# A change to a kernel

A Trainium2 kernel in Tile. Each change is traced through the code before it is run; then its result is given, and at the end why.

## The inputs

From the reference program:

~~~python
D_MODEL = 1024
BATCH = 1
SEQ = 1024
DEPTH = 2
GRID_W = 64
CTX_LEN = 256
N_MIXERS = 4
EPS = 1e-6
ROPE_THETA = 10000.0
Q_BLOCK = 128
FNET_GROUPS = 8
FNET_GROUP_DIM = D_MODEL // FNET_GROUPS
DIFF_HEAD_DIM = 64
DIFF_HEADS = D_MODEL // (2 * DIFF_HEAD_DIM)
HGRN_EXPAND = 128
HGRN_HEADS = D_MODEL // HGRN_EXPAND
HGRN_HEAD_V = D_MODEL // HGRN_HEADS
HGRN_FORGET_DIM = HGRN_HEADS * HGRN_EXPAND
HGRN_CHUNK = 64
GQA_HEAD_DIM = 128
GQA_Q_HEADS = D_MODEL // GQA_HEAD_DIM
GQA_KV_HEADS = 2
GQA_GROUP = GQA_Q_HEADS // GQA_KV_HEADS
D_FF = -(-8 * D_MODEL // (3 * 256)) * 256
N_FNET_LAYERS = len(range(0, DEPTH, N_MIXERS))
N_DIFF_LAYERS = len(range(1, DEPTH, N_MIXERS))
N_HGRN_LAYERS = len(range(2, DEPTH, N_MIXERS))
N_GQA_LAYERS = len(range(3, DEPTH, N_MIXERS))
kernel_name = 'hybrid_interleaved_dit_trunk'
_drawn_inputs = setup_inputs
def setup_inputs(seed: int = 0) -> dict:
    key = jax.random.key(seed)
    ks = iter(jax.random.split(key, 32))
    D = D_MODEL
    def nrm(shape, scale):
        return jax.random.normal(next(ks), shape, jnp.float32) * scale
    def gain(shape):
        return 1.0 + nrm(shape, 0.05)
    return {
        'x': nrm((BATCH, SEQ, D), 1.0),
        'c': nrm((BATCH, D), 1.0),
        'ctx': nrm((BATCH, CTX_LEN, D), 1.0),
        'c_ctx': nrm((D,), 1.0),
        'w_ada': nrm((DEPTH, D, 6 * D), 0.5 * D ** -0.5),
        'b_ada': nrm((DEPTH, 6 * D), 0.02),
        'norm_gain': gain((DEPTH, 2, D)),
        'ffn_w_in': nrm((DEPTH, D, 2 * D_FF), D ** -0.5),
        'ffn_w_out': nrm((DEPTH, D_FF, D), D_FF ** -0.5),
        'fnet_w_out': nrm((N_FNET_LAYERS, D, D), D ** -0.5),
        'fnet_b_out': nrm((N_FNET_LAYERS, D), 0.02),
        'diff_w_in': nrm((N_DIFF_LAYERS, D, 3 * D), D ** -0.5),
        'diff_q_gain': gain((N_DIFF_LAYERS, 2, DIFF_HEAD_DIM)),
        'diff_k_gain': gain((N_DIFF_LAYERS, 2, DIFF_HEAD_DIM)),
        'diff_lambda': nrm((N_DIFF_LAYERS, 4, DIFF_HEAD_DIM), 0.1),
        'diff_subln_gain': gain((N_DIFF_LAYERS, 2 * DIFF_HEAD_DIM)),
        'diff_w_out': nrm((N_DIFF_LAYERS, D, D), D ** -0.5),
        'hgrn_w_in': nrm((N_HGRN_LAYERS, D, 5 * D), D ** -0.5),
        'hgrn_lower_bound': nrm((2, DEPTH, HGRN_FORGET_DIM), 1.0),
        'hgrn_norm_gain': gain((N_HGRN_LAYERS, HGRN_HEAD_V)),
        'hgrn_w_out': nrm((N_HGRN_LAYERS, D, D), D ** -0.5),
        'gqa_w_in': nrm((N_GQA_LAYERS, D, (GQA_Q_HEADS + 2 * GQA_KV_HEADS) * GQA_HEAD_DIM), D ** -0.5),
        'gqa_q_gain': gain((N_GQA_LAYERS, GQA_HEAD_DIM)),
        'gqa_k_gain': gain((N_GQA_LAYERS, GQA_HEAD_DIM)),
        'gqa_w_out': nrm((N_GQA_LAYERS, D, D), D ** -0.5),
    }
def setup_inputs(seed=0):
    import zlib
    import numpy as np
    out = dict(_drawn_inputs(seed))
    spreads = {}
    factors = {'fnet_b_out': 8.0,
     'diff_q_gain': 8.0,
     'diff_k_gain': 8.0,
     'diff_lambda': 4.231,
     'diff_subln_gain': 5.649}
    for name, (base, spread) in spreads.items():
        noise = np.random.default_rng([zlib.crc32(name.encode()), seed]).standard_normal(out[name].shape)
        drawn = base * np.exp(spread * noise) if base else spread * noise
        out[name] = __import__('jax').numpy.asarray(drawn.astype(out[name].dtype))
    for name, factor in factors.items():
        out[name] = (out[name] * factor).astype(out[name].dtype)
    return out
~~~

## The kernel

This version passes the check below. Parts that the changes do not touch are left out, as marked.

~~~python
import math
from contextlib import ExitStack
import numpy as np
import concourse.bass as bass
import concourse.tile as tile
from concourse import mybir
from concourse.masks import make_identity
F32 = mybir.dt.float32
F32R = mybir.dt.float32r
BF16 = mybir.dt.bfloat16
I32 = mybir.dt.int32
AF = mybir.ActivationFunctionType
ALU = mybir.AluOpType
AX = mybir.AxisListType
PSUM = bass.MemoryType.PSUM
DRAM = bass.MemoryType.DRAM
P = 128
D = 1024
NC = D // P
L = 1024
LC = 256
T = L + LC
# ... lines 23 to 28 left out
TGS = [(0, 512, 0), (512, 512, 0), (1024, 256, 1)]
def trunk(tc, a, dbg=None, stop=99):
    nc = tc.nc
    V, S, G, PE = nc.vector, nc.scalar, nc.gpsimd, nc.tensor
    es = ExitStack()
    cst = es.enter_context(tc.tile_pool(name="cst", bufs=1))
    dram = es.enter_context(tc.tile_pool(name="scratch", bufs=1, space=DRAM))
    def r32(ap):
        return ap.bitcast(F32)
    def mm3(out, wh, wl, mh, ml, start, stop):
        PE.matmul(out, wh, mh, start=start, stop=False)
        PE.matmul(out, wh, ml, start=False, stop=False)
        PE.matmul(out, wl, mh, start=False, stop=stop)
    def split(hl, src, lo_eng=None):
        S.activation(out=hl[:, 0], in_=src, func=AF.Copy)
        (lo_eng or V).tensor_tensor(out=hl[:, 1], in0=src, in1=r32(hl[:, 0]), op=ALU.subtract)
    def rsqrt_ops(y, v, t, steps=3):
        yi = y.bitcast(I32)
        V.tensor_scalar(yi, v.bitcast(I32), 1, None, op0=ALU.logical_shift_right)
        yield
        V.tensor_scalar(yi, yi, -1, 0x5F3759DF, op0=ALU.mult, op1=ALU.add)
        yield
        for _ in range(steps):
            V.tensor_tensor(out=t, in0=y, in1=y, op=ALU.mult)
            yield
            V.scalar_tensor_tensor(out=t, in0=t, scalar=-0.5, in1=v, op0=ALU.mult, op1=ALU.mult)
            yield
            V.scalar_tensor_tensor(out=y, in0=t, scalar=1.5, in1=y, op0=ALU.add, op1=ALU.mult)
            yield
    def run(*gens):
        gens = list(gens)
        while gens:
            for g in list(gens):
                try:
                    next(g)
# ... lines 64 to 67 left out
    pend = []
    def later(n, fn):
        pend.append([n, fn])
    def tick(n=1):
        for _ in range(n):
            due = []
            for p in pend:
                p[0] -= 1
                if p[0] <= 0:
                    due.append(p)
            for p in due:
                pend.remove(p)
                p[1]()
    def flush():
        while pend:
            tick()
    ident = cst.tile([P, P], F32, name="ident")
    make_identity(nc, ident)
    identr = cst.tile([P, P], F32R, name="identr")
    V.tensor_copy(identr, ident)
    ones = cst.tile([P, P], F32, name="ones")
    V.memset(ones, 1.0)
    main = ExitStack()
    ps = main.enter_context(tc.tile_pool(name="ps", bufs=8, space=PSUM, reuse_waits="tile"))
    wp = main.enter_context(tc.tile_pool(name="wp", bufs=8))
    sp = main.enter_context(tc.tile_pool(name="sp", bufs=4))
    up = main.enter_context(tc.tile_pool(name="up", bufs=1))
    turn = [0]
    def unit(k, dtype=F32R):
        return up.tile([P, 2, 512], dtype, name=f"un{k}", bufs=1)
    def bank():
# ... lines 99 to 105 stand in the diff
    def u2():
        return up.tile([P, 2, 256], F32R, name="u2", bufs=10)
    def s2():
        return sp.tile([P, 512], F32, name="s2", bufs=4)
    def whl():
        return wp.tile([P, 2, 512], F32R, name="whl", bufs=8)
    def wbig(name):
        return wp.tile([P, 1024], F32, name=name, tag="whl", bufs=8)
    def wload(src, lo_eng=None):
        raw = wp.tile([P, 512], F32, name="raw", bufs=3)
        if len(src.shape) == 3:
            nc.sync.dma_start(raw.rearrange("p (a b) -> p a b", a=src.shape[1]), src)
# ... lines 118 to 120 left out
        split(w, raw, lo_eng)
# ... lines 122 to 125 left out
    fm = ph1.enter_context(tc.tile_pool(name="fm", bufs=1, side="right"))
    mo = fm.tile([P, 2, 4, 512], F32R, name="mo")
    me = fm.tile([P, 2, 2, 512], F32R, name="me")
    mc = fm.tile([P, 2, 2, 256], F32R, name="mc")
    cs = cst.tile([P, 2, P], F32, name="cs")
    PAIRS = (0, 2, 1, 3)
    xs_ = {}
    for n, i in enumerate(PAIRS):
# ... lines 134 to 136 left out
        G.dma_start(mo[:, :, i], a["dfto"][:, i * P:(i + 1) * P, :].rearrange("s p k -> p s k"))
        if n % 2:
            j = n // 2
            G.dma_start(me[:, :, j], a["dfte"][:, j * P:(j + 1) * P, :].rearrange("s p k -> p s k"))
    rows1 = fm.tile([112, P], F32, name="rows1")
    rows2 = fm.tile([41, P], F32, name="rows2")
# ... lines 143 to 149 left out
    cond = cst.tile([P, NC, 2], F32, name="cond")
    bada = [vec[:, 16:64], vec[:, 64:112]]
    gain = [[vec[:, 112 + 16 * l + 8 * m:120 + 16 * l + 8 * m] for m in range(2)] for l in range(2)]
    fnet_b = vec[:, 144:152]
    subln = vec[:, 152:153]
    mods = [cst.tile([P, 2, 48], F32, name=f"mods{l}") for l in range(2)]
    def vectors():
        pv = bank()
        PE.transpose(out=pv[:, 0:112], in_=rows1, identity=ident[:112, :112])
        PE.transpose(out=pv[:, 112:153], in_=rows2, identity=ident[:41, :41])
        V.tensor_copy(vec, pv[:, 0:153])
        S.activation(out=cond[:, :, 0], in_=vec[:, 0:8], func=AF.Silu)
        S.activation(out=cond[:, :, 1], in_=vec[:, 8:16], func=AF.Silu)
    def ada_pe(l, half):
        pp = bank(), bank()
        n = 0
        for ch in range(NC):
            for q in range(2):
                w = wp.tile([P, 512], F32, name="wada", tag="raw" if n % 5 < 3 else "araw", bufs=3 if n % 5 < 3 else 2)
                n += 1
                c0 = half * 1024 + q * 512
                nc.sync.dma_start(w, a["w_ada"][l, ch * P:(ch + 1) * P, c0:c0 + 512])
                PE.matmul(pp[q][0:2, :], cond[:, ch, :], w, start=ch == 0, stop=ch == NC - 1)
                yield
        ms = [s2() for _ in range(2)]
        for q in range(2):
            V.tensor_copy(ms[q][0:2, :], pp[q][0:2, :])
        yield
        pt = bank()
        for k in range(8):
            PE.transpose(out=pt[:, 2 * k:2 * k + 2], in_=ms[k // 4][0:2, (k % 4) * P:(k % 4 + 1) * P], identity=ident[0:2, 0:2])
        V.tensor_tensor(out=mods[l][:, :, half * 8:half * 8 + 8], in0=pt[:, 0:16].rearrange("p (k c) -> p c k", c=2),
                        in1=bada[l][:, half * 8:half * 8 + 8].unsqueeze(1).broadcast_to([P, 2, 8]), op=ALU.add)
    def ada_steps(l, blk, conds, dve, wbuf=None, abuf=None, ahead=1, lag=2):
        accs = {c: abuf(c) if abuf else wp.tile([P, 512], F32, name=f"acc{c}", bufs=1) for c in conds}
        ws = {}
        def araw(name):
            return wp.tile([P, 512], F32, name=name, tag="araw", bufs=2)
        def load(ch):
            if ch < NC:
# ... lines 190 to 203 stand in the diff
            load(ch + ahead)
            yield None
            w = ws[ch]
            for c in conds:
                sc = cond[:, ch, c:c + 1]
                if ch == 0:
                    S.activation(out=accs[c], in_=w, func=AF.Copy, scale=sc)
                elif c in dve:
                    V.scalar_tensor_tensor(out=accs[c], in0=w, scalar=sc, in1=accs[c], op0=ALU.mult, op1=ALU.add)
                else:
                    pr = araw("prod") if wbuf else w if c == conds[-1] else wp.tile([P, 512], F32, name="prod", bufs=1)
                    S.activation(out=pr, in_=w, func=AF.Copy, scale=sc)
                    G.tensor_tensor(out=accs[c], in0=accs[c], in1=pr, op=ALU.add)
        if abuf:
# ... lines 218 to 222 left out
    def ada_chain(l, blks, dve=(), done=None):
        late = []
        def finish():
            blk, fin = late.pop()
            fin()
            if done:
                done(blk)
        for blk, conds, *kw in blks:
            n = 0
            for fin in ada_steps(l, blk, conds, dve, **(kw[0] if kw else {})):
                if fin:
                    late.append((blk, fin))
                    break
                n += 1
                if late and n == 5:
                    finish()
                yield True
            else:
                if done:
                    done(blk)
        while late:
            for _ in range(3):
                yield True
            finish()
    def pump(g, n):
        for _ in range(n):
            if next(g, "end") == "end":
                return
    def mod(l, c, kind):
        return mods[l][:, c, kind * 8:kind * 8 + 8]
    def amul(l, c, which):
        t = cst.tile([P, NC], F32, name=f"amul{l}{c}{which}")
        V.scalar_tensor_tensor(out=t, in0=mod(l, c, 1 + 3 * which), scalar=1.0, in1=gain[l][which],
                               op0=ALU.add, op1=ALU.mult)
        return t
    fds = {dh: [unit(8 * dh + k) for k in range(8)] for dh in range(2)}
    xcs = []
    for i in range(2):
        x = unit(16 + i, F32).rearrange("p s d -> p (s d)")
        nc.sync.dma_start(x, xc[i * P:(i + 1) * P, :])
        xcs.append(x)
        if i == 0:
            G.dma_start(mc, a["dftc"].rearrange("s (i p) k -> p s i k", p=P))
            nc.sync.dma_start(cs, a["dftg"].rearrange("m p k -> p m k"))
# ... lines 267 to 274 left out
    def rstd_ops(nm):
        ss = rs[nm]
        V.tensor_scalar(ss[:, 0], ss[:, 0], 1.0 / D, EPS, op0=ALU.mult, op1=ALU.add)
# ... lines 278 to 280 left out
    def fold(i, dh):
        xa, xb = (xs_[i, h][:, dh * 512:(dh + 1) * 512] for h in range(2))
        r = rs[f"x{i}"][:, 1]
        S.activation(out=xb, in_=xb, func=AF.Copy, scale=r[:, 1:2])
        V.tensor_scalar(xa, xa, r[:, 0:1], None, op0=ALU.mult)
        yield
        f = s2()
        V.tensor_tensor(out=f, in0=xa, in1=xb, op=ALU.subtract)
        yield
        fo[i, dh] = fds[dh][i]
        S.activation(out=fo[i, dh][:, 0], in_=f, func=AF.Copy)
        G.tensor_tensor(out=xa, in0=xa, in1=xb, op=ALU.add)
        yield
        V.tensor_tensor(out=fo[i, dh][:, 1], in0=f, in1=r32(fo[i, dh][:, 0]), op=ALU.subtract)
        yield
        if i >= 2:
# ... lines 297 to 299 left out
            for m, op in enumerate((ALU.add, ALU.subtract)):
                f = s2()
                G.tensor_tensor(out=f, in0=x0, in1=xa, op=op)
                fs.append(f)
            for m in range(2):
                u = fe[m, j, dh] = fds[dh][4 + 2 * j + m]
                S.activation(out=u[:, 0], in_=fs[m], func=AF.Copy)
                V.tensor_tensor(out=u[:, 1], in0=fs[m], in1=r32(u[:, 0]), op=ALU.subtract)
                yield
    uo, ue = {}, {}
    def odd_mm(pt, i, dc):
        u = fo[i, dc // 4]
        dsl = slice((dc % 4) * P, (dc % 4 + 1) * P)
        mm3(pt, u[:, 0, dsl], u[:, 1, dsl], mo[:, 0, i], mo[:, 1, i], i == PAIRS[0], i == PAIRS[-1])
    def even_mm(dc):
        pt = bank()
        dsl = slice((dc % 4) * P, (dc % 4 + 1) * P)
        for m in range(2):
            msl = slice(m * 256, (m + 1) * 256)
            for j in range(2):
                u = fe[m, j, dc // 4]
                mm3(pt[:, msl], u[:, 0, dsl], u[:, 1, dsl], me[:, 0, j, msl], me[:, 1, j, msl], j == 0, j == 1)
        return pt
    def uslot(dc, e):
        return unit((18, 19, 20, 0, 1, 2, 3, 4)[2 * dc + e]) if dc < 4 else whl()
    def even_evac(dc, pt):
        u = ue[dc] = uslot(dc, 1)
        p3 = pt.rearrange("p (m k) -> p m k", m=2)
        hl = [u[:, s].rearrange("p (k m) -> p m k", m=2) for s in range(2)]
        S.activation(out=hl[0], in_=p3, func=AF.Copy)
        V.tensor_tensor(out=hl[1], in0=p3, in1=r32(hl[0]), op=ALU.subtract)
    def odd_evac(dc, pt):
        uo[dc] = uslot(dc, 0)
        split(uo[dc], pt)
    ada_sc = ada_pe(0, 1)
    half = []
    def own_buf(k):
        if not half:
            for u in (2, 3, 4, 16, 17):
# ... lines 339 to 346 stand in the diff
    run(rstd_ops(f"x{PAIRS[0]}"))
    for n, i in enumerate(PAIRS):
        run(fold(i, 0))
        if n == 0:
            pts = {dc: bank() for dc in range(4)}
        if n == 3:
            vectors()
            pump(ada_sc, 16)
        for dc in range(4):
            odd_mm(pts[dc], i, dc)
        if n < 3:
            nx = PAIRS[n + 1]
            squares([xs_[nx, h] for h in range(2)], f"x{nx}")
            run(rstd_ops(f"x{nx}"), fold(i, 1))
        else:
            run(fold(i, 1))
    for dc in range(4):
# ... lines 364 to 370 stand in the diff
            odd_mm(pt, i, dc)
        odd_evac(dc, pt)
        even_evac(dc, even_mm(dc))
        if dc == 4:
            pump(ada_sc, 1)
        if dc == 5:
            pump(ada_sc, 1)
            A1.extend(amul(0, c, 0) for c in range(2))
        if dc == 6:
            squares(xcs, "c")
            run(rstd_ops("c"))
    fc = {}
    for dq in range(4):
        for i in range(2):
            dsl = slice(dq * 256, (dq + 1) * 256)
            hl = fc[i, dq] = u2()
            r = rs["c"][:, 1, i:i + 1]
            S.activation(out=hl[:, 0], in_=xcs[i][:, dsl], func=AF.Copy, scale=r)
            V.scalar_tensor_tensor(out=hl[:, 1], in0=xcs[i][:, dsl], scalar=r, in1=r32(hl[:, 0]),
# ... lines 390 to 395 stand in the diff
            f = fc[i, dc // 2]
# ... lines 397 to 449 stand in the diff
        for j in range(n // P):
            x = wbig("xr")
            nc.sync.dma_start(x, (xc if c else xl)[(0 if c else t0) + j * P:(0 if c else t0) + (j + 1) * P, :])
            xs.append(x)
        return xs
# ... lines 455 to 467 stand in the diff
            while waiting:
                waiting.pop(0)()
    def shift():
        sh = sp.tile([P, NC, 2], F32, name="sh", bufs=1)
        for c in range(2):
            V.tensor_scalar(sh[:, :, c], mod(0, c, 0), 16.0 if c else 32.0, None, op0=ALU.mult)
        pz = bank()
        for k in range(NC):
            PE.matmul(pz[:, 2 * k:2 * k + 2], cs[:, 0], sh[:, k], start=True, stop=True)
        V.tensor_tensor(out=y0, in0=y0, in1=pz[:, 0:16].rearrange("p (k c) -> p c k", c=2), op=ALU.add)
        hl = sp.tile([P, 2, 2, NC], F32R, name="y0hl", bufs=1)
        V.tensor_copy(hl[:, 0], y0)
        V.tensor_tensor(out=hl[:, 1], in0=y0, in1=r32(hl[:, 0]), op=ALU.subtract)
# ... lines 481 to 496 stand in the diff
    XT = xp.tile([P, NC, T], F32, name="XT")
    def xturn(g, xs):
        t0, n, c = TGS[g]
        for k in range(NC):
            pt = bank()
# ... lines 502 to 508 stand in the diff
        for k in range(NC):
            xk = XT[:, k, t0:t0 + n]
            if k == 0:
                S.activation(out=acc, in_=xk, func=AF.Square)
# ... lines 513 to 519 stand in the diff
                PE.matmul(pt[:, 2 * j:2 * j + 2], acc[:, j * P:(j + 1) * P], ones[:, 0:2], start=True, stop=True)
            sm = sp.tile([P, 3, 8], F32, name="sm", bufs=2)
            v, y, t = sm[:, 0, 0:nt], sm[:, 1, 0:nt], sm[:, 2, 0:nt]
            V.tensor_scalar(v, pt[:, 0:2 * nt:2], 1.0 / D, EPS, op0=ALU.mult, op1=ALU.add)
            rsqrt(y, v, t)
            dg = s2()[:, 0:n].rearrange("p (j q) -> p j q", j=nt)
            V.tensor_tensor(out=dg, in0=ident.unsqueeze(1).broadcast_to([P, nt, P]),
                            in1=y.unsqueeze(2).broadcast_to([P, nt, P]), op=ALU.mult)
            later(d2, lambda: apply(dg))
        def apply(dg):
            rb = bank()[:, 0:n]
            PE.matmul(rb, ones, dg.rearrange("p j q -> p (j q)"), start=True, stop=True)
            for k in range(NC):
                tt = s2()[:, 0:n]
                V.scalar_tensor_tensor(out=tt, in0=XT[:, k, t0:t0 + n], scalar=Am[:, k:k + 1], in1=rb,
                                       op0=ALU.mult, op1=ALU.mult)
# ... lines 536 to 581 stand in the diff
        def win(f):
            return [[wload(a["ffn_w_in"][l, h * 512:(h + 1) * 512, c0:c0 + P].rearrange("(k p) n -> p k n", p=P))
                     for h in range(2)] for c0 in (f * P, DFF + f * P)]
        def gate_up(f, wu, gs):
            sil = {}
            for part in range(2):
                for g in gs:
                    n = TGS[g][1]
                    pt = bank()[:, 0:n]
                    for k in range(NC):
                        ksl = slice((k % 4) * P, (k % 4 + 1) * P)
                        w = wu[part][k // 4]
                        mm3(pt, w[:, 0, ksl], w[:, 1, ksl], hs[g][k][:, 0], hs[g][k][:, 1], k == 0, k == NC - 1)
                    if part == 0:
                        sil[g] = s2()[:, 0:n]
                        S.activation(out=sil[g], in_=pt, func=AF.Silu)
                    else:
                        V.tensor_tensor(out=sil[g], in0=pt, in1=sil[g], op=ALU.mult)
                        acts[f, g] = u4a() if n == 512 else u2()
                        split(acts[f, g], sil[g])
                    tick()
        def wout(fs):
            return {(f, h): wload(a["ffn_w_out"][l, f * P:(f + 1) * P, h * 512:(h + 1) * 512]) for h in range(2) for f in fs}
        def down(fs, wo, g):
            t0, n, c = TGS[g]
            for nn in range(NC):
                nsl = slice((nn % 4) * P, (nn % 4 + 1) * P)
                pt = bank()[:, 0:n]
                for f in fs:
                    w = wo[f, nn // 4]
                    mm3(pt, w[:, 0, nsl], w[:, 1, nsl], acts[f, g][:, 0], acts[f, g][:, 1], f == fs[0], f == fs[-1])
                xs = XT[:, nn, t0:t0 + n]
                V.scalar_tensor_tensor(out=xs, in0=pt, scalar=gmod[c][:, nn:nn + 1], in1=xs, op0=ALU.mult, op1=ALU.add)
                if nn % 4 == 3:
                    tick()
        for b, fs in enumerate(blocks[:-2]):
# ... lines 618 to 627 stand in the diff
            per_block(b)
            wo = wout(fs)
            for g in tgs:
                down(fs, wo, g)
        fa, fb = NF - 2, NF - 1
        gate_up(fa, win(fa), tgs)
        per_block(NF // 2 - 1)
        wb = win(fb)
        wo = None
        for g in tgs:
            gate_up(fb, wb, (g,))
            if wo is None:
                wo = wout((fa, fb))
            down((fa, fb), wo, g)
            flush()
            after(g)
    xres = dram.tile([P, NC, L], F32, name="xres")
    h1 = {}
    A3 = {}
    def mods1(blk):
        if blk == 3:
            for c in range(2):
                A3[c] = amul(1, c, 0)
    ada1_ = ada_chain(1, [(blk, (0, 1) if blk < 4 else (0,)) for blk in range(12)], done=mods1)
    def pace(g):
        def step():
# ... lines 654 to 659 stand in the diff
                pass
            pace(ada1_)
    def after0(g):
        t0, n, c = TGS[g]
        if c == 0:
            nc.sync.dma_start(xres[:, :, t0:t0 + n], XT[:, :, t0:t0 + n])
        h1[g] = hunits(g)
        norm_mod(g, A3[c], mod(1, c, 0), h1[g], d1=3, d2=1)
    ffn(0, ORD, hs, [mod(0, c, 5) for c in range(2)], ada1, after0)
    if dbg and "XT0b" in dbg:
        nc.sync.dma_start(dbg["XT0b"], XT)
    kD = dram.tile([2 * H, P, T], F32, name="kD")
    qD = dram.tile([2 * H, P, L], F32, name="qD")
    vD = dram.tile([2, T, D], F32, name="vD")
    def qkv_w(cb):
        return [wload(a["diff_w_in"][0, k * P:(k + 1) * P, cb * 512:(cb + 1) * 512]) for k in range(NC)]
    def qkv_mm(t, ws):
        g, tl = (t // 4, t % 4)
        tsl = slice(tl * P, (tl + 1) * P)
        pt = bank()
        for k in range(NC):
            hk = h1[g][k]
            PE.matmul(pt, hk[:, 0, tsl], ws[k][:, 0], start=k == 0, stop=False)
            PE.matmul(pt, hk[:, 0, tsl], ws[k][:, 1], start=False, stop=False)
            PE.matmul(pt, hk[:, 1, tsl], ws[k][:, 0], start=False, stop=k == NC - 1)
        return pt
    def v_tile(t, cb, ws):
        pt = qkv_mm(t, ws)
        vv = u4()
        split(vv, pt)
        nc.sync.dma_start(vD[:, t * P:(t + 1) * P, (cb - 4) * 512:(cb - 3) * 512].rearrange("s p e -> p s e"), r32(vv))
        tick()
    ws = qkv_w(4)
    for t in (4, 5, 6, 7, 0, 1, 2, 3, 8, 9):
        if t in (0, 8):
            flush()
        v_tile(t, 4, ws)
    flush()
# ... lines 698 to 704 left out
    for j, nm in enumerate(("diff_q_gain", "diff_k_gain")):
        nc.sync.dma_start(gns[:, j, :], a[nm].rearrange("o c d -> o (c d)").broadcast_to([P, P]))
    V.tensor_scalar(gns[:, 0, :], gns[:, 0, :], HD ** -0.5, None, op0=ALU.mult)
    for j in range(2):
        for s in range(2):
            for cc in range(2):
                V.tensor_tensor(out=tabs[:, j, s, :, cc * HD:(cc + 1) * HD], in0=rope[:, s],
                                in1=gns[:, j, cc * HD:(cc + 1) * HD].unsqueeze(1).broadcast_to([P, 8, HD]), op=ALU.mult)
    def q2(nm, bufs=2):
        return qp.tile([P, 512], F32, name=nm, bufs=bufs)
    def qk_tiles(ts, cb, typ, ws):
        n = len(ts)
        sm = sp.tile([P, 3, 16], F32, name="smq", bufs=2)
        pts = []
        for i, t in enumerate(ts):
            pt = qkv_mm(t, ws)
            sq = q2("sq")
            S.activation(out=sq, in_=pt, func=AF.Square)
            V.tensor_reduce(out=sm[:, 0, 8 * i:8 * i + 8], in_=sq.rearrange("p (b d) -> p b d", b=8), axis=AX.X, op=ALU.add)
# ... lines 724 to 747 left out
        def fin(t, hl):
# ... lines 749 to 754 left out
            dst = (qD if typ == 0 else kD)
# ... lines 756 to 775 left out
    pss = ph4.enter_context(tc.tile_pool(name="pss", bufs=2, space=PSUM, reuse_waits="tile"))
# ... lines 777 to 780 left out
    V.tensor_tensor(out=lpp, in0=lp[:, 0:4:2], in1=lp[:, 1:4:2], op=ALU.mult)
    ls = cst.tile([P, 4], F32, name="ls")
    V.tensor_reduce(out=ls[:, 0:2], in_=lpp, axis=AX.X, op=ALU.add)
    S.activation(out=ls[:, 2:4], in_=ls[:, 0:2], func=AF.Exp)
    nlam = cst.tile([P, 1], F32, name="nlam")
    V.tensor_tensor(out=nlam, in0=ls[:, 3:4], in1=ls[:, 2:3], op=ALU.subtract)
# ... lines 787 to 810 left out
    def qk_units(h, qg):
# ... lines 812 to 822 left out
        def unit(j, c):
            jsl = slice(j * P, (j + 1) * P)
            col = lambda i: st[:, i, j:j + 1]
            sc = pss.tile([P, 2, 512], F32, name="sc")
            for bk in range(2):
                scores(sc[:, bk], c, jsl, slice(bk * 512, (bk + 1) * 512))
            if c == 0:
                ct[j] = pst.tile([P, 2, LC], F32, name="ct", bufs=1)
                for cc in range(2):
                    scores(ct[j][:, cc], cc, jsl, slice(L, T))
            e = ap.tile([P, T], F32, name=f"e{c}", bufs=NE[c])
            V.tensor_scalar(e[:, 0:L], sc.rearrange("p a b -> p (a b)"), -1.0, 3.0e38, op0=ALU.mult, op1=ALU.min, accum_out=col(c))
            V.tensor_scalar(e[:, L:T], ct[j][:, c], -1.0, col(c), op0=ALU.mult, op1=ALU.min, accum_out=col(4 + c))
            S.activation(out=e, in_=e, func=AF.Exp, scale=-1.0, bias=col(4 + c), accum_out=col(10 + c))
            es_[c] = e
            if c == 1:
                V.reciprocal(col(12), col(11))
                V.scalar_tensor_tensor(out=col(12), in0=col(12), scalar=nlam, in1=col(10), op0=ALU.mult, op1=ALU.mult)
                if j in POOLM:
                    G.tensor_tensor(out=es_[1], in0=es_[1], in1=col(12).broadcast_to([P, T]), op=ALU.mult)
                else:
                    S.activation(out=es_[1], in_=es_[1], func=AF.Copy, scale=col(12))
                G.tensor_tensor(out=es_[0], in0=es_[0], in1=es_[1], op=ALU.add)
                wts[j] = es_[0]
        return [lambda j=j, c=c: unit(j, c) for j in range(4) for c in range(2)], st, wts
    posts = {}
    def post(h, qg, po, st):
# ... lines 850 to 852 left out
        of = ap.tile([P, 512], F32, name="of", bufs=1)
        S.activation(out=of, in_=po, func=AF.Copy)
        def p1():
            pt = pst.tile([P, 512], F32, name="pt")
            for j in range(4):
                PE.transpose(out=pt[:, j * P:(j + 1) * P], in_=of[:, j * P:(j + 1) * P], identity=ident)
            on = ap.tile([P, 512], F32, name="on", bufs=2)
# ... lines 860 to 876 left out
        def p2(q, on):
            pt = pst.tile([P, 512], F32, name="pt")
# ... lines 879 to 883 left out
            S.activation(out=oT[q, h], in_=pt, func=AF.Copy, scale=sg)
        later(2, p1)
# ... lines 886 to 894 left out
    def advance(target):
        nonlocal done
        while done < target:
# ... lines 898 to 905 left out
    for gi, (h, qg) in enumerate(groups):
# ... lines 907 to 909 left out
        for kt in range(10):
            pt = pst.tile([P, 512], F32, name="pt")
            for j in range(4):
                PE.transpose(out=pt[:, j * P:(j + 1) * P], in_=wts[j][:, kt * P:(kt + 1) * P], identity=ident)
            wt = ap.tile([P, 2, 512], F32R, name="wt", bufs=3)
            split(wt, pt)
            advance(8 * (gi + 1) + LEAD + (8 * (kt + 1) + 9) // 10)
            PE.matmul(po, vs[:, 0, kt], wt[:, 0], start=kt == 0, stop=False)
            PE.matmul(po, vs[:, 1, kt], wt[:, 0], start=False, stop=False)
            PE.matmul(po, vs[:, 0, kt], wt[:, 1], start=False, stop=kt == 9)
            tick()
        post(h, qg, po, st)
    flush()
# ... lines 923 to 929 left out
    wp = ph5.enter_context(tc.tile_pool(name="wp5", bufs=8, reuse_waits="tile"))
    sp = ph5.enter_context(tc.tile_pool(name="sp5", bufs=6, reuse_waits="tile"))
    up5 = ph5.enter_context(tc.tile_pool(name="up5", bufs=8, reuse_waits="tile"))
    def osplit(g):
        os_ = []
        for k in range(NC):
            o = up5.tile([P, 2, 512], F32R, name="u4a", bufs=8)
            split(o, oT[g, k])
            os_.append(o)
        return os_
    xp = ph5.enter_context(tc.tile_pool(name="xp5", bufs=1, side="right", reuse_waits="tile"))
    XT = xp.tile([P, NC, L], F32, name="XT5")
    A4 = amul(1, 0, 1)
    hs = {}
    for g in range(2):
# ... lines 945 to 951 stand in the diff
    if dbg and "XT1a" in dbg:
        nc.sync.dma_start(dbg["XT1a"], XT)
    out = a["out"].rearrange("o t d -> (o t) d")
    def store(g):
        t0, n, c = TGS[g]
        for j in range(n // P):
            tsl = slice(t0 + j * P, t0 + (j + 1) * P)
            o = wp.tile([P, 2, 512], F32, name="o", tag="raw2", bufs=2)
            for q in range(2):
                pt = bank()
                for k in range(4):
                    PE.transpose(out=pt[:, k * P:(k + 1) * P], in_=XT[:, q * 4 + k, tsl], identity=ident)
                (S.copy if q else V.tensor_copy)(out=o[:, q], in_=pt)
            nc.sync.dma_start(out[tsl, :], o.rearrange("p a b -> p (a b)"))
    ffn(1, (0, 1), hs, [mod(1, 0, 5)], lambda b: None, store)
    flush()
# ... lines 968 to 977 left out
def consts():
    l = np.arange(512)[:, None]
    def cols(c, s, n):
        w = 2 * np.pi / n
        return lambda rows: np.concatenate([np.cos(w * ((rows * c) % n)), np.sin(w * ((rows * s) % n))], axis=1)
    me = np.concatenate([cols(4 * np.arange(129), 4 * np.arange(1, 128), 1024)(l[:256]),
                         cols(4 * np.arange(128) + 2, 4 * np.arange(128) + 2, 1024)(l[:256])], axis=1) / 32
# ... lines 985 to 992 left out
    an = np.concatenate([(t // 64).astype(f32)[:, None] * inv, (t % 64).astype(f32)[:, None] * inv], axis=1).astype(f32)
# ... lines 994 to 996 left out
_INS = ["x", "c", "ctx", "c_ctx", "w_ada", "b_ada", "norm_gain", "ffn_w_in", "ffn_w_out", "fnet_w_out", "fnet_b_out",
        "diff_w_in", "diff_q_gain", "diff_k_gain", "diff_lambda", "diff_subln_gain", "diff_w_out"]
# ... lines 999 to 1011 left out
~~~

## The check

Each version is built for the chip and then run in the instruction-level simulator with its race detector on. The run must end, and the outputs must be finite and agree with the reference within bounds. A version can fail by a data race, a semaphore race, a deadlock, NaN or inf, wrong values, a read of memory that it has not written, or a refusal by the build. The simulator fills memory that was never written with NaN and refuses most reads of bytes that still belong to an earlier tile. Tile gives a tile its slot at its first write; tiles of one tag take their slots in the order in which the code first writes them, while other ready work may be reordered; a deadlock over slots is found when the kernel is built.

## Change 1, to the kernel above

~~~diff
--- before.py
+++ after.py
@@ -99,7 +99,7 @@
         return ps.tile([P, 512], F32, name="ps")
     def u4():
         turn[0] += 1
-        return unit((0, 1, 18, 19, 20)[turn[0] % 5])
+        return unit((2, 3, 4, 16, 17)[turn[0] % 5])
     def u4a():
         return u4() if up5 is None else up5.tile([P, 2, 512], F32R, name="u4a", bufs=8)
     up5 = None
@@ -190,14 +190,13 @@
                 ws[ch] = wbuf(ch) if wbuf else araw("aw")
                 nc.sync.dma_start(ws[ch], a["w_ada"][l, ch * P:(ch + 1) * P, blk * 512:(blk + 1) * 512])
         def fin():
-            pt = bank()
-            nn = len(conds)
-            for i, c in enumerate(conds):
+            for c in conds:
+                pt = bank()
                 for j in range(4):
-                    PE.matmul(pt[:, 8 * i + 2 * j:8 * i + 2 * j + 2], accs[c][:, j * P:(j + 1) * P], ones[:, 0:2], start=True, stop=True)
-            V.tensor_tensor(out=mods[l][:, conds[0]:conds[0] + nn, blk * 4:blk * 4 + 4],
-                            in0=pt[:, 0:8 * nn:2].rearrange("p (c j) -> p c j", j=4),
-                            in1=bada[l][:, blk * 4:blk * 4 + 4].unsqueeze(1).broadcast_to([P, nn, 4]), op=ALU.add)
+                    PE.transpose(out=pt[:, j * P:(j + 1) * P], in_=accs[c][:, j * P:(j + 1) * P], identity=ident)
+                dst = mods[l][:, c, blk * 4:blk * 4 + 4]
+                V.tensor_reduce(out=dst, in_=pt.rearrange("p (j d) -> p j d", j=4), axis=AX.X, op=ALU.add)
+                V.tensor_tensor(out=dst, in0=dst, in1=bada[l][:, blk * 4:blk * 4 + 4], op=ALU.add)
         for ch in range(ahead):
             load(ch)
         for ch in range(NC):
@@ -339,8 +338,8 @@
                 t = unit(u, F32)
                 half.extend(t[:, s] for s in range(2))
         return half[k]
-    own = [{"wbuf": lambda ch: own_buf(4 + ch % 6), "abuf": lambda c, n=n: own_buf(2 * n + c), "ahead": 5} for n in range(2)]
-    ada0 = ada_chain(0, [(4, (0, 1)), (5, (0, 1))] + [(blk, (0, 1), own[n % 2]) for n, blk in enumerate((0, 1, 6, 7, 8, 9))]
+    own = [{"wbuf": lambda ch: own_buf(4 + ch % 6), "abuf": lambda c, n=n: own_buf(2 * n + c), "ahead": 3} for n in range(2)]
+    ada0 = ada_chain(0, [(blk, (0, 1), own[n % 2]) for n, blk in enumerate((0, 1, 6, 7, 8, 9))]
                      + [(10, (0, 1)), (11, (0, 1))], dve=(0,), done=lambda blk: ada_done(blk))
     pts = {}
     squares([xs_[PAIRS[0], h] for h in range(2)], f"x{PAIRS[0]}")
@@ -364,7 +363,6 @@
         odd_evac(dc, pts[dc])
         even_evac(dc, even_mm(dc))
     A1 = []
-    gbd = []
     for dc in range(4, 8):
         pt = bank()
         for i in PAIRS:
@@ -390,6 +388,8 @@
                                    op0=ALU.mult, op1=ALU.subtract)
     yts = {}
     y0 = cst.tile([P, 2, NC], F32, name="y0")
+    csu = fm.tile([P, 2, 2, P], F32R, name="csu")
+    split(csu, cs)
     def ctx_dft(dc):
         pt = bank()
         for i in range(2):
@@ -397,53 +397,56 @@
             dsl = slice((dc % 2) * P, (dc % 2 + 1) * P)
             mm3(pt[:, 0:256], f[:, 0, dsl], f[:, 1, dsl], mc[:, 0, i], mc[:, 1, i], i == 0, i == 1)
         uc = sp.tile([P, 2, 256], F32R, name="uc", tag="s2", bufs=4)
-        split(uc, pt[:, 0:256])
+        sc = A1[1][:, dc:dc + 1]
+        S.activation(out=uc[:, 0], in_=pt[:, 0:256], func=AF.Copy, scale=sc)
+        V.scalar_tensor_tensor(out=uc[:, 1], in0=pt[:, 0:256], scalar=sc, in1=r32(uc[:, 0]), op0=ALU.mult, op1=ALU.subtract)
         return uc
     def group_mats(dc):
-        out = []
-        for c in range(2):
-            m = fm.tile([P, 2, 2, P], F32R, name=f"csa{c}", bufs=2)
-            sc = A1[c][:, dc:dc + 1]
-            S.activation(out=m[:, 0], in_=cs, func=AF.Copy, scale=sc)
-            V.scalar_tensor_tensor(out=m[:, 1], in0=cs, scalar=sc, in1=r32(m[:, 0]), op0=ALU.mult, op1=ALU.subtract)
-            out.append(m)
-        return out
+        m = fm.tile([P, 2, 2, P], F32R, name="csa", bufs=2)
+        sc = A1[0][:, dc:dc + 1]
+        S.activation(out=m[:, 0], in_=cs, func=AF.Copy, scale=sc)
+        V.scalar_tensor_tensor(out=m[:, 1], in0=cs, scalar=sc, in1=r32(m[:, 0]), op0=ALU.mult, op1=ALU.subtract)
+        return m
     def group_dft(dc, uc, ms):
-        def group(out, m, u, sl, c=0):
-            mm3(out, ms[c][:, 0, m], ms[c][:, 1, m], u[:, 0, sl], u[:, 1, sl], True, True)
+        def group(out, mat, m, u, sl):
+            mm3(out, mat[:, 0, m], mat[:, 1, m], u[:, 0, sl], u[:, 1, sl], True, True)
         y2 = unit(16 + dc % 2, F32)
         pp, pq = bank(), bank()
-        group(pp[:, 0:258], 0, ue[dc], slice(0, 258))
-        group(pq[:, 0:256], 1, ue[dc], slice(256, 512))
-        q = s2()
-        S.activation(out=q[:, 0:255], in_=pq[:, 1:256], func=AF.Copy)
-        V.tensor_copy(y2[:, :, 0:1].rearrange("p a b -> p (a b)"), pp[:, 0:257:256])
-        V.tensor_tensor(out=y2[:, 0, 2:512:2], in0=pp[:, 1:256], in1=q[:, 0:255], op=ALU.subtract)
-        V.tensor_tensor(out=y2[:, 1, 510:0:-2], in0=pp[:, 1:256], in1=q[:, 0:255], op=ALU.add)
+        group(pp[:, 0:258], ms, 0, ue[dc], slice(0, 258))
+        group(pq[:, 0:256], ms, 1, ue[dc], slice(256, 512))
+        pr = fm.tile([P, 512], F32, name="gp", bufs=2)
+        p, q = pr[:, 0:257], pr[:, 257:512]
+        S.activation(out=q, in_=pq[:, 1:256], func=AF.Copy)
+        S.activation(out=p, in_=pp[:, 0:257], func=AF.Copy)
         pp = bank()
-        group(pp[:, 0:256], 0, uo[dc], slice(0, 256))
-        group(pp[:, 256:512], 1, uo[dc], slice(256, 512))
-        q = s2()
-        S.activation(out=q[:, 0:256], in_=pp[:, 256:512], func=AF.Copy)
-        V.tensor_tensor(out=y2[:, 0, 1:512:2], in0=pp[:, 0:256], in1=q[:, 0:256], op=ALU.subtract)
-        V.tensor_tensor(out=y2[:, 1, 511:0:-2], in0=pp[:, 0:256], in1=q[:, 0:256], op=ALU.add)
+        group(pp[:, 0:256], ms, 0, uo[dc], slice(0, 256))
+        group(pp[:, 256:512], ms, 1, uo[dc], slice(256, 512))
+        o = s2()
+        V.tensor_copy(o, pp)
+        G.tensor_copy(y2[:, :, 0:1].rearrange("p a b -> p (a b)"), p[:, 0:257:256])
+        G.tensor_tensor(out=y2[:, 1, 510:0:-2], in0=p[:, 1:256], in1=q[:, 0:255], op=ALU.add)
+        G.tensor_tensor(out=y2[:, 1, 511:0:-2], in0=o[:, 0:256], in1=o[:, 256:512], op=ALU.add)
+        G.tensor_tensor(out=y2[:, 0, 2:512:2], in0=p[:, 1:256], in1=q[:, 0:255], op=ALU.subtract)
+        G.tensor_tensor(out=y2[:, 0, 1:512:2], in0=o[:, 0:256], in1=o[:, 256:512], op=ALU.subtract)
         G.tensor_copy(y0[:, 0, dc:dc + 1], y2[:, 0, 0:1])
-        for g in (1, 0):
-            yts[g, dc] = unit(8 + dc if g else (5, 6, 7, 18, 19, 20, 0, 1)[dc])
-            split(yts[g, dc], y2[:, g])
         pp = bank()
-        group(pp[:, 0:256], 0, uc, slice(0, 256), 1)
-        group(pp[:, 256:512], 1, uc, slice(0, 256), 1)
+        group(pp[:, 0:256], csu, 0, uc, slice(0, 256))
+        group(pp[:, 256:512], csu, 1, uc, slice(0, 256))
         q = s2()
         S.activation(out=q[:, 1:128], in_=pp[:, 385:512], func=AF.Copy)
-        yc = q[:, 256:512]
+        yc = ycs[:, dc % 2]
         V.tensor_copy(yc[:, 0:129:128], pp[:, 0:129:128])
         V.tensor_tensor(out=yc[:, 1:128], in0=pp[:, 1:128], in1=q[:, 1:128], op=ALU.subtract)
         V.tensor_tensor(out=yc[:, 255:128:-1], in0=pp[:, 1:128], in1=q[:, 1:128], op=ALU.add)
         G.tensor_copy(y0[:, 1, dc:dc + 1], yc[:, 0:1])
-        y = u2()
-        split(y, yc)
-        yts[2, dc] = y
+        def rest():
+            for g in (1, 0):
+                yts[g, dc] = unit(8 + dc if g else (5, 6, 7, 18, 19, 20, 0, 1)[dc])
+                split(yts[g, dc], y2[:, g])
+            y = u2()
+            split(y, yc)
+            yts[2, dc] = y
+        return rest
     def xload(g):
         t0, n, c = TGS[g]
         xs = []
@@ -455,13 +458,13 @@
     gb = cst.tile([P, 2, NC], F32, name="gb")
     A2 = {}
     waiting = []
+    ada_g = ada_pe(0, 2)
+    def g1_done():
+        for c in range(2):
+            V.tensor_tensor(out=gb[:, c], in0=mod(0, c, 2), in1=fnet_b, op=ALU.mult)
     def ada_done(blk):
-        if blk == 5:
-            for c in range(2):
-                V.tensor_tensor(out=gb[:, c], in0=mod(0, c, 2), in1=fnet_b, op=ALU.mult)
-            gbd.append(1)
         if blk == 1:
-            shift()
+            later(2, shift)
         if blk == 9:
             for c in range(2):
                 A2[c] = amul(0, c, 1)
@@ -481,16 +484,23 @@
         for c in range(2):
             for k in range(NC):
                 G.tensor_copy(yts[2 * c, k][:, :, 0:1], hl[:, :, c, k:k + 1])
-    prev = None
+    ycs = sp.tile([P, 2, 256], F32, name="ycs", tag="nacc", bufs=1)
+    prev = rest = None
     xr = {}
     for dc in range(NC + 1):
         cur = (ctx_dft(dc), group_mats(dc)) if dc < NC else None
         if dc:
-            group_dft(dc - 1, *prev)
-            pump(ada0, 3 if dc <= 4 else 2)
+            nxt = group_dft(dc - 1, *prev)
+            if rest:
+                rest()
+            rest = nxt
+            pump(ada_g, 3 if dc < 7 else 1)
+            if dc == 8:
+                g1_done()
         if dc == 6:
             xr[1] = xload(1)
         prev = cur
+    rest()
     ph1.close()
     ph2 = ExitStack()
     xp = ph2.enter_context(tc.tile_pool(name="xp", bufs=1, side="right", reuse_waits="tile"))
@@ -502,7 +512,8 @@
             for j, x in enumerate(xs):
                 PE.transpose(out=pt[:, j * P:(j + 1) * P], in_=x[:, k * P:(k + 1) * P], identity=ident)
             S.activation(out=XT[:, k, t0:t0 + n], in_=pt[:, 0:n], func=AF.Identity, bias=gb[:, c, k:k + 1])
-    def norm_mod(g, Am, sh, hs, d1=3, d2=1):
+    ready = set()
+    def norm_mod(g, Am, sh, hs, d1=3, d2=1, pool=False):
         t0, n, c = TGS[g]
         nt = n // P
         acc = sp.tile([P, 512], F32, name="nacc", bufs=1)[:, 0:n]
@@ -513,7 +524,7 @@
             else:
                 sq = s2()[:, 0:n]
                 S.activation(out=sq, in_=xk, func=AF.Square)
-                V.tensor_tensor(out=acc, in0=acc, in1=sq, op=ALU.add)
+                (G if pool else V).tensor_tensor(out=acc, in0=acc, in1=sq, op=ALU.add)
         def rstd():
             pt = bank()
             for j in range(nt):
@@ -536,46 +547,52 @@
                 S.activation(out=hs[k][:, 0], in_=tt, func=AF.Identity, bias=sh[:, k:k + 1])
                 V.scalar_tensor_tensor(out=hs[k][:, 1], in0=tt, scalar=sh[:, k:k + 1], in1=r32(hs[k][:, 0]),
                                        op0=ALU.add, op1=ALU.subtract)
+            ready.add(id(hs))
         later(d1, rstd)
     def out_units(w, n):
         return [wload(w[h * 512:(h + 1) * 512, n * P:(n + 1) * P].rearrange("(k p) n -> p k n", p=P)) for h in range(2)]
-    def proj_resid(g, w, ins, gmod, each=None):
-        t0, n, c = TGS[g]
+    def proj_resid(gs, w, ins, gmod, each=None):
+        nxt = out_units(w, 0)
         for nn in range(NC):
-            wu = out_units(w, nn)
-            pt = bank()[:, 0:n]
-            for k in range(NC):
-                ksl = slice((k % 4) * P, (k % 4 + 1) * P)
-                mm3(pt, wu[k // 4][:, 0, ksl], wu[k // 4][:, 1, ksl], ins[k][:, 0], ins[k][:, 1], k == 0, k == NC - 1)
-            xs = XT[:, nn, t0:t0 + n]
-            V.scalar_tensor_tensor(out=xs, in0=pt, scalar=gmod[c][:, nn:nn + 1], in1=xs, op0=ALU.mult, op1=ALU.add)
+            wu, nxt = nxt, out_units(w, nn + 1) if nn + 1 < NC else None
+            for g in gs:
+                t0, n, c = TGS[g]
+                pt = bank()[:, 0:n]
+                for k in range(NC):
+                    ksl = slice((k % 4) * P, (k % 4 + 1) * P)
+                    mm3(pt, wu[k // 4][:, 0, ksl], wu[k // 4][:, 1, ksl], ins(g, k)[:, 0], ins(g, k)[:, 1], k == 0, k == NC - 1)
+                xs = XT[:, nn, t0:t0 + n]
+                V.scalar_tensor_tensor(out=xs, in0=pt, scalar=gmod[c][:, nn:nn + 1], in1=xs, op0=ALU.mult, op1=ALU.add)
+                if g != gs[-1]:
+                    tick()
             if each:
                 each(nn)
             tick()
     def hunits(g):
-        return [u2() if g == 2 else unit(8 + k if g else (2, 3, 4, 5, 6, 7, 16, 17)[k]) for k in range(NC)]
+        return [u2() if g == 2 else unit(8 + k if g else (5, 6, 7, 18, 19, 20, 0, 1)[k]) for k in range(NC)]
     g1 = [mod(0, c, 2) for c in range(2)]
-    while not gbd:
-        next(ada0)
     hs = {}
     ORD = (1, 0, 2)
     def fnet_norm(g):
         hs[g] = hunits(g)
-        norm_mod(g, A2[TGS[g][2]], mod(0, TGS[g][2], 3), hs[g])
+        norm_mod(g, A2[TGS[g][2]], mod(0, TGS[g][2], 3), hs[g], d1=2, pool=True)
+    def each1(nn):
+        pump(ada0, 4)
+        if nn == 1:
+            xr[0] = xload(0)
+        if nn == 5:
+            xturn(0, xr[0])
+            xr[2] = xload(2)
+        if nn == 7:
+            xturn(2, xr[2])
     xturn(1, xr[1])
-    for n, g in enumerate(ORD):
-        nx = ORD[n + 1] if n < 2 else None
-        def each(nn):
-            pump(ada0, 4)
-            if nx is not None and nn == 1:
-                xr[nx] = xload(nx)
-            if nx is not None and nn == 5:
-                xturn(nx, xr[nx])
-        proj_resid(g, a["fnet_w_out"][0], [yts[g, k] for k in range(NC)], g1, each)
-        if A2:
-            fnet_norm(g)
-        else:
-            waiting.append(lambda g=g: fnet_norm(g))
+    proj_resid((1,), a["fnet_w_out"][0], lambda g, k: yts[g, k], g1, each1)
+    waiting.append(lambda: fnet_norm(1))
+    proj_resid((0, 2), a["fnet_w_out"][0], lambda g, k: yts[g, k], g1, lambda nn: pump(ada0, 4 if nn < 6 else 1))
+    while not A2:
+        next(ada0)
+    fnet_norm(0)
+    later(4, lambda: fnet_norm(2))
     def ffn(l, tgs, hs, gmod, per_block, after):
         blocks = [tuple(range(2 * b, 2 * b + 2)) for b in range(NF // 2 - 1)] + [(NF - 2,), (NF - 1,)]
         acts = {}
@@ -618,10 +635,10 @@
             if b == 0:
                 wus = [win(f) for f in fs]
                 for g in tgs:
+                    while id(hs.get(g)) not in ready:
+                        tick()
                     for f in fs:
                         gate_up(f, wus[f], (g,))
-                    if g != tgs[-1] and pend:
-                        flush()
             else:
                 for f in fs:
                     gate_up(f, win(f), tgs)
@@ -654,6 +671,7 @@
             if next(g, "end") != "end":
                 later(1, step)
         step()
+    pace(ada0)
     def ada1(b):
         if b == 0:
             for _ in ada0:
@@ -945,7 +963,8 @@
         t0, n, c = TGS[g]
         nc.sync.dma_start(XT[:, :, t0:t0 + n], xres[:, :, t0:t0 + n])
     for g in range(2):
-        proj_resid(g, a["diff_w_out"][0], osplit(g), [mod(1, 0, 2)])
+        os_ = osplit(g)
+        proj_resid((g,), a["diff_w_out"][0], lambda g, k: os_[k], [mod(1, 0, 2)])
         hs[g] = [(op.tile([P, 2, 512], F32R, name="h5", tag="oT") if g else up5.tile([P, 2, 512], F32R, name="h5"))
                  for _ in range(NC)]
         norm_mod(g, A4, mod(1, 0, 3), hs[g])
~~~

### Trace

1. Inventory, in diff order.
- `u4` rotates over units (2,3,4,16,17).
- `fin` uses one bank per condition, four transposes and a reduce.
- `own` has ahead 3; `ada0` loses blocks 4 and 5; `gbd` goes.
- New `csu`; `uc` carries the context scale; `csa` is one tag.
- `group_dft` moves the combines to Pool through `gp` and `o`, and returns `rest`.
- `ada_g = ada_pe(0, 2)` and `g1_done` replace blocks 4 and 5; `shift` is delayed; `ycs` takes tag `nacc`.
- `norm_mod` gains `ready` and `pool`; `proj_resid` takes a list of groups and prefetches weights.
- `hunits(0)` moves to (5,6,7,18,19,20,0,1); `ffn` waits on `ready`; `pace(ada0)` is added; layer 1 uses a lambda.

2. `fin`: `accs[c]` holds per-partition partial sums. Transposing chunk j puts those 128 partitions on the free axis, and the reduce over `d` gives [P,4]. This equals the old product with ones. Everything is fp32, and the Vector reduce has one PSUM input. `dst` is then read and written in place on the same engine, ordered by Tile.

3. Does `ada_g` finish before `gb` is read? `ada_pe` needs 16 steps for the weights, a 17th for `ms`, and an 18th for transposes and add. dc 1 to 6 pump 3 each, which is 18. Columns 2048 to 3071 fill `mods[0][:, :, 16:24]`, which is kind 2, as blocks 4 and 5 did. `g1_done` comes at dc 8, before `xturn(1, ...)`, the first reader of `gb`.
The two `pp` banks stay held from dc 1 to dc 6. Six of eight remain, and slots come from a free pool. One `group_dft` holds `pp` and `pq`, then single banks, so no cycle forms.

4. Context scale: `ctx_dft` puts channels on partitions, and `csa1` scaled the contracted channel rows by `A1[1]`. Scaling `uc` rows by the same column gives the same product with the unscaled `csu`. The lo half is `pt*sc - hi`, with one PSUM input. `split(csu, cs)` is written before the loop.

5. Group combines: `p` is 257 columns and `q` 255, together the 512 of `gp`. `p[:, 0:257:256]` gives entries 0 and 256. Steps 2..510 and 510..2 have 255 entries; 1..511 and 511..1 have 256. So both rows of `y2` are fully written. All Pool operands (`p`, `q`, `o`, `y2`) are SBUF, as the Trainium skill's ban on PSUM for GpSimd requires. The negative step was used on Vector before; the skill does not say that Pool refuses it, and its SBUF addressing is by hardware pattern too.

6. Does the deferred `rest` see overwritten data? Iteration dc emits `group_dft(dc-1)`, then `rest` of dc-2. The same-parity `y2` and `ycs` half are next written in the following iteration, after that `rest`. At dc 8 `rest` of 6 runs, and the last call handles 7. The closure keeps its own `dc`, `y2` and `yc`.

7. Slots of `s2` (4): `uc` of dc and dc-1, `o`, `q` make four. The older `uc` is read by matmuls emitted before the next `uc` write. `ms` at dc 6 takes two more after `o` and `q` have their readers emitted. `u2`: `fc` pairs are released by `ctx_dft` before each `yts[2, k]` needs the slot.

8. Space: `fm` loses 8192 B (`csa0`, `csa1`) and gains 4096 + 2048 + 4096 = 10240. Is there room? `mo` 16384, `me` 8192, `mc` 4096, rows 1024, plus 10240 is 39936. `XT`, in the same right-hand place after `ph1`, needs 8·1280·4 = 40960 under the same main pools and passes there. Any left-out small `fm` tiles have 1024 B; those lines are not shown. `ycs` is 2048 B, the size of `nacc`.

9. Own buffers: units 2, 3, 4 held `ue`/`uo` of dc 2 and 3, and 16, 17 held `y2`; all readers precede the first `ada0` step, in `each1(0)`. Weight slots 4 + ch%6 with ahead 3 are reused only after their readers, with dependencies tracked.

10. Is `shift` early enough? Blocks take 8 steps; block 1's `fin` runs at step 21, five steps into block 6. `each1` pumps 4, so this is nn 5. `later(2, shift)` fires at the tick of nn 6. Only `yts[0]` and `yts[2]` are altered, and they are first read in `proj_resid((0, 2), ...)`. The tail of `ada_steps` is left out; if it yielded two more per block, step 25 at nn 6 still lets `shift` fire at nn 7.

11. `whl` (8) in the first projection: after `xload(0)` at nn 1, four `xr` plus two prefetched; nn 2 adds two, making eight. At nn 3 the pair for nn 2 has been read. `xturn(0, ...)` frees four at nn 5 before `xload(2)` takes two.

12. `nacc` has one slot: do `fnet_norm` calls overlap? Block 9 finishes at step 53, that is 32 + 21, nn 5 of the second projection. `waiting` was filled at step 32. With two ticks per nn, `rstd` for group 1 runs at nn 6's first tick and `apply` at its second. `fnet_norm(0)` follows. In `ffn`, its `rstd` runs at tick 2 and `apply` at tick 3; `fnet_norm(2)` starts at tick 4. `rstd` and `apply` for group 2 are ticks 6 and 7, before group 2's `gate_up`. At most `sil`, `dg` and moving `tt` tiles share `s2`.

13. Unit swap: `hunits(0)` covers exactly the units of `yts[0]`, already read. `u4` now covers exactly the own units, whose last reader is block 9's `fin`, before `ffn`. In `v_tile`, `u4` and `h1` are disjoint.

14. `ready` uses `id(hs)`: could a freed list's id be reused in layer 1? Group 0's `apply` runs in the eight ticks of the second projection. Group 1's `rstd` is at tick 3 and `apply` at tick 4, exactly the four ticks of group 0's two `gate_up` calls. So even a false match reads written tiles. The lambda over `os_` is consumed before `os_` is rebound.

15. `pace(ada0)` beside `ada1`'s exhaustion: a later `step` gets "end" and stops. Blocks 10 and 11 complete by `per_block(0)`, before `down` reads kind 5.

16. No fault has a line behind it. The riskiest access is the column-0 overwrite of `yts[0]`/`yts[2]` by the delayed `shift`, closed by `later(2, shift)` firing at nn 6 of the first projection. Residual doubt lies in slot pressure and any left-out `fm` tiles. A pass is expected.

Verdict before the run: it passes the check (chance of passing: 80 in 100).

### Result

The version passed the check.

## Why change 1 passed

A near version deadlocked:

~~~text
DeadlockException: Deadlock detected!
Tile nacc_2660 (needed by I-2661, InstActivation from kernel.py::523) is waiting for a slot of tag 'nacc' (without tag= or offset=, a tile's tag is its name) of pool 'sp' (bufs=1); all of that tag's slots are held by nacc_2629.
Tile whl_3277 (needed by I-3278, InstActivation from kernel.py::43) is waiting for a slot of tag 'whl' (without tag= or offset=, a tile's tag is its name) of pool 'wp' (bufs=8); all of that tag's slots are held by whl_2706, whl_2711, whl_2716, whl_2721, whl_2726, whl_2731, whl_2736, whl_2741.
[cut]
~~~

From that version to this one:

~~~diff
--- before.py
+++ after.py
@@ -465,5 +465,5 @@
     def ada_done(blk):
         if blk == 1:
-            shift()
+            later(2, shift)
         if blk == 9:
             for c in range(2):
@@ -553,6 +553,7 @@
         return [wload(w[h * 512:(h + 1) * 512, n * P:(n + 1) * P].rearrange("(k p) n -> p k n", p=P)) for h in range(2)]
     def proj_resid(gs, w, ins, gmod, each=None):
+        nxt = out_units(w, 0)
         for nn in range(NC):
-            wu = out_units(w, nn)
+            wu, nxt = nxt, out_units(w, nn + 1) if nn + 1 < NC else None
             for g in gs:
                 t0, n, c = TGS[g]
@@ -563,4 +564,6 @@
                 xs = XT[:, nn, t0:t0 + n]
                 V.scalar_tensor_tensor(out=xs, in0=pt, scalar=gmod[c][:, nn:nn + 1], in1=xs, op0=ALU.mult, op1=ALU.add)
+                if g != gs[-1]:
+                    tick()
             if each:
                 each(nn)
@@ -573,10 +576,5 @@
     def fnet_norm(g):
         hs[g] = hunits(g)
-        norm_mod(g, A2[TGS[g][2]], mod(0, TGS[g][2], 3), hs[g], *((3, 1) if g else (3, 1)), pool=True)
-    def when_ready(g):
-        if A2:
-            fnet_norm(g)
-        else:
-            waiting.append(lambda: fnet_norm(g))
+        norm_mod(g, A2[TGS[g][2]], mod(0, TGS[g][2], 3), hs[g], d1=2, pool=True)
     def each1(nn):
         pump(ada0, 4)
@@ -590,10 +588,10 @@
     xturn(1, xr[1])
     proj_resid((1,), a["fnet_w_out"][0], lambda g, k: yts[g, k], g1, each1)
-    when_ready(1)
+    waiting.append(lambda: fnet_norm(1))
     proj_resid((0, 2), a["fnet_w_out"][0], lambda g, k: yts[g, k], g1, lambda nn: pump(ada0, 4 if nn < 6 else 1))
     while not A2:
         next(ada0)
-    for g in (0, 2):
-        when_ready(g)
+    fnet_norm(0)
+    later(4, lambda: fnet_norm(2))
     def ffn(l, tgs, hs, gmod, per_block, after):
         blocks = [tuple(range(2 * b, 2 * b + 2)) for b in range(NF // 2 - 1)] + [(NF - 2,), (NF - 1,)]
@@ -638,5 +636,5 @@
                 wus = [win(f) for f in fs]
                 for g in tgs:
-                    while id(hs[g]) not in ready:
+                    while id(hs.get(g)) not in ready:
                         tick()
                     for f in fs:
~~~

The riskiest place is `nacc`, one slot (`bufs=1`). `norm_mod` writes `acc` at once, but its last reader, the matmuls in `rstd`, is emitted only when `later(d1, rstd)` fires. A second `norm_mod` before that tick asks for a slot whose release lies later in the code.

The near version did this with `for g in (0, 2): when_ready(g)`: no tick stands between. Its message fits: nacc_2660 waits on nacc_2629. The 31 ids between are one `acc`, eight squares, seven `sq` tiles, seven adds and eight `hunits` tiles, so the calls are back to back, and groups 0 and 2 are the only two that the printed code calls so. The eight whl tiles held, five ids apart, are likely block 0's `win`, with their readers stuck behind. The rest of the cycle is cut from the message.

Here `later(4, lambda: fnet_norm(2))` with `d1=2` puts group 0's `rstd` at tick 2, `apply` at 3 and group 2's norm at 4, all within group 1's four `gate_up` ticks. `while id(hs.get(g)) not in ready: tick()` would tolerate an absent list, though the loop asks for group 2's only after tick 8, when it is already set. The deciding rule, tiles of one tag first written in code order, comes from the check's text; the message shows only that nacc_2629 held the one slot.

The trace in hindsight. Step 12 decided it: it asks about the single `nacc` slot and its ticks 2, 3, 4, 6 and 7 recount correctly, as do step 10's 21 and step 11's eight `whl`. Two small claims are false. Step 10, "Only `yts[0]` and `yts[2]` are altered": `shift` also updates `y0` in place. Step 12, "At most `sil`, `dg` and moving `tt` tiles share `s2`": the `sq` tiles of `norm_mod(2)` use it too, at tick 4. Step 16 names `shift` as the riskiest access; the near run shows it was `nacc`. Steps 8 and 10 leaned on left-out lines (any small `fm` tiles, the tail of `ada_steps`); the pass settles the space and slot doubts for the build. Pool's negative step on a chip is not run.

To carry over. When a change moves deferred callbacks over a tag with one slot, count the ticks between each write of that tile and the emission of its last reader, and check that the next user's first write comes after it.
